# A change to a kernel

A Trainium2 kernel in Tile. Each change is traced through the code before it is run; then its result is given, and at the end why.

## The inputs

From the reference program:

~~~python
D_MODEL = 1024
BATCH = 1
SEQ = 256
DEPTH = 2
GRID_W = 64
CTX_LEN = 256
HEAD_DIM = 64
FOURIER_GROUPS = 4
FOURIER_GROUP_CH = 64
FOURIER_W = FOURIER_GROUPS * FOURIER_GROUP_CH
G_HEADS = 8
G_KV = 2
G_GROUP = G_HEADS // G_KV
W_HEADS = 4
W_KV = 2
W_GROUP = W_HEADS // W_KV
WINDOW = 128
Q_BLOCK = 128
N_BRANCH = 3
SPLIT_SIZES = (FOURIER_W,
               G_HEADS * HEAD_DIM, G_KV * HEAD_DIM, G_KV * HEAD_DIM,
               W_HEADS * HEAD_DIM, W_KV * HEAD_DIM, W_KV * HEAD_DIM,
               N_BRANCH * D_MODEL)
IN_W = sum(SPLIT_SIZES)
ROPE_THETA = 10000.0
N_EXPERTS = 16
CAPACITY_FACTOR = 2
EXPERT_FF = D_MODEL
EPS = 1e-6
NEG_INF = -1e30
MEM_LEN = 256
RMS_EPS = 1e-6
ROPE_THETA_2 = 500000.0
ROPE_FRACTION = 4
MOBA_HEADS = 6
MOBA_DIM = 64
MOBA_BLOCK = 256
MOBA_TOPK = 3
MOBA_Q_BLOCK = 64
DIFF_HEADS = 4
DIFF_QK_DIM = 32
DIFF_V_DIM = 64
SB_HEADS = 6
SB_DIM = 64
XATTN_HEADS = 4
XATTN_DIM = 128
MOBA_W = MOBA_HEADS * MOBA_DIM
SB_W = SB_HEADS * SB_DIM
def setup_inputs(seed=0):
    out = dict(first_inputs(seed))
    for name, value in second_inputs(seed + 1).items():
        if name != "x":
            out[name + "_2"] = value
    return out
def setup_inputs(seed=0):
    import zlib
    import numpy as np
    out = dict(_drawn_inputs(seed))
    spreads = {}
    factors = {'b_ada': 3.779,
     'norm1_g': 4.07,
     'q_norm_g': 8.0,
     'k_norm_g': 8.0,
     'sink': 8.0,
     'norm2_g': 2.988,
     'attn_norm_g_2': 3.559,
     'diff_lambda_q1_2': 4.236,
     'diff_lambda_k1_2': 4.689,
     'diff_head_norm_g_2': 8.0,
     'xattn_norm_g_2': 8.0,
     'mem_norm_g_2': 8.0,
     'final_norm_g_2': 2.734}
    for name, (base, spread) in spreads.items():
        noise = np.random.default_rng([zlib.crc32(name.encode()), seed]).standard_normal(out[name].shape)
        drawn = base * np.exp(spread * noise) if base else spread * noise
        out[name] = __import__('jax').numpy.asarray(drawn.astype(out[name].dtype))
    for name, factor in factors.items():
        out[name] = (out[name] * factor).astype(out[name].dtype)
    return out
~~~

## The kernel

This version passes the check below. Parts that the changes do not touch are left out, as marked.

~~~python
import heapq
import math
from contextlib import ExitStack, contextmanager
import numpy as np
import concourse.bacc as bacc
import concourse.bass as bass
import concourse.tile as tile
from concourse import mybir
from concourse.bass_utils import run_bass_kernel_spmd
F32 = mybir.dt.float32
F32R = mybir.dt.float32r
BF16 = mybir.dt.bfloat16
# ... lines 13 to 22 left out
C_STRICT = C_IOTA + 32
C_KEEP = C_STRICT + 128
C_TRI = C_KEEP
C_BAND = C_TRI + 128
C_SUF = C_BAND + 128
C_INV = C_SUF + 128
C_DFT = C_INV + 24
# ... lines 30 to 39 stand in the diff
SHARED = {"PT": ("Vx", "Vc", "kf")}
MIXED = ("HH", "HL", "OH", "OL", "QA", "QB", "KX", "KC", "DFT", "G0", "G1", "XC")
PSUM_TAGS = ("lin", "aux", "acc")
O_LF, O_GQ, O_GK, O_GV, O_WQ, O_WK, O_WV, O_GATE = 0, 256, 768, 896, 1024, 1280, 1408, 1536
def constants():
    c = np.zeros((128, C_END), np.float32)
    c[:, C_ID:C_ID + 128] = np.eye(128)
# ... lines 47 to 52 left out
    for g in range(2):
        s = slice(64 * g, 64 * g + 64)
# ... lines 55 to 60 left out
    cs = np.cos(ang.astype(np.float64)).astype(np.float32)
    sn = np.sin(ang.astype(np.float64)).astype(np.float32)
    cd = np.repeat(cs, 2, axis=1)
# ... lines 64 to 80 left out
for _name, _w in (("c", 16), ("b_ada", 96), ("norm1_g", 16), ("norm2_g", 16), ("attn_norm_g_2", 16), ("xattn_norm_g_2", 16),
                  ("mem_norm_g_2", 16), ("final_g", 8), ("b2p", 32), ("norm2p", 16), ("gqk", 256), ("sink", 8), ("hng", 128), ("w_router", 256)):
    SMALL[_name] = (SMALL_KEEP, _w)
    SMALL_KEEP += _w
def extras(f):
# ... lines 86 to 90 left out
    parts = [cols(c)] + [cols(f[k]) for k in ("b_ada", "norm1_g", "norm2_g", "attn_norm_g_2", "xattn_norm_g_2", "mem_norm_g_2", "final_g")]
    b2 = f["b_ada"].reshape(2, 6, 1024)[:, 3:5]
# ... lines 93 to 98 left out
def reduction_pieces():
    from fractions import Fraction
    two_pi = Fraction(62831853071795864769252867665590057683943387987502, 10 ** 49)
    M, Q = [], []
    rest, lsb = two_pi * 4096, Fraction(2) ** 8
    for _ in range(8):
        p = round(rest / lsb) * lsb
        M.append(float(p))
        rest, lsb = rest - p, lsb / 128
    rest, lsb = two_pi, Fraction(2) ** -9
    for _ in range(3):
# ... lines 110 to 112 left out
    return M, Q
class Buffer:
    def __init__(self, make, row=0, after=None):
        self.make, self.row, self.after = make, row, after
        self.tile = None
        self.seen, self.ops = [], []
    def get(self):
        if self.tile is None:
# ... lines 121 to 128 left out
    def rearrange(self, *a, **k):
        return View(self.buf, self.ap.rearrange(*a, **k))
# ... lines 131 to 141 left out
class Plan:
    UNITS = ("tensor", "scalar", "vector", "gpsimd", "sync")
    class Unit:
        def __init__(self, plan, u, eng):
            self.plan, self.u, self.eng = plan, u, eng
        def __getattr__(self, name):
            fn = getattr(self.eng, name)
            def call(*args, **kw):
                self.plan.add([(self.u, name, fn, args, kw)])
            return call
    def __init__(self, nc):
        self.bass = nc
        for u, name in enumerate(self.UNITS):
# ... lines 155 to 162 left out
    def joined(self, cost=None):
        self.joint = []
        yield
        if cost is not None:
# ... lines 167 to 235 left out
        self.add([(self.UNITS.index(u), name, getattr(getattr(self.bass, u), name), args, kw) for u, name, args, kw in calls])
    def add(self, calls):
# ... lines 238 to 244 left out
        for write, group in ((False, ins), (True, outs)):
            for v in group:
# ... lines 247 to 250 left out
                for e in v.buf.seen:
                    j, q0, q1, m, wr = e
                    hit = (write or wr) and q0 < p1 and p0 < q1 and m & bits
                    if hit and j != i:
                        deps.add(j)
# ... lines 256 to 261 left out
                if not found and v.buf.after is not None:
# ... lines 263 to 273 left out
        if self.joint is not None:
# ... lines 275 to 281 left out
    def graph(self):
        n = len(self.ops)
        succ = [[] for _ in range(n)]
# ... lines 285 to 294 left out
    def run_list(self, succ, alts, prio, back=False):
# ... lines 296 to 300 left out
        for js in succ:
            for j, _ in js:
# ... lines 303 to 305 left out
        unit = [-1] * n
        free = [0.0] * 5
        avail = [[] for _ in range(5)]
        wait = [[] for _ in range(5)]
# ... lines 310 to 315 left out
        while left:
            bt, bu = None, -1
            for u in range(5):
                a, w = avail[u], wait[u]
                while a and unit[a[0][1]] >= 0:
                    pop(a)
                while w and unit[w[0][1]] >= 0:
                    pop(w)
                t = free[u] if a else max(free[u], w[0][0]) if w else None
                if t is not None and (bt is None or t < bt):
                    bt, bu = t, u
            w, a = wait[bu], avail[bu]
            while w and w[0][0] <= bt:
                i = pop(w)[1]
                if unit[i] < 0:
# ... lines 331 to 335 left out
            if bank is not None:
# ... lines 337 to 347 left out
            start[i], unit[i] = bt, bu
            free[bu] = end
            if bank is not None:
# ... lines 351 to 359 left out
        return start, unit
    def order(self, rounds=8):
        n = len(self.ops)
        succ = self.graph()
        back = [[] for _ in range(n)]
# ... lines 365 to 371 left out
        for r in range(rounds):
# ... lines 373 to 376 left out
            if best is None or end < best[0]:
# ... lines 378 to 380 left out
            bk, _ = self.run_list(back, fixed, [-e for e in fin], True)
# ... lines 382 to 384 left out
    def issue(self):
        order, unit = self.order()
        for i in order:
            for fn, args, kw in self.ops[i][unit[i]]:
# ... lines 389 to 392 left out
class Net:
    def __init__(self, tc, A, out, ctx, dbg=None, stop=None):
        self.tc, self.nc, self.A, self.out = tc, Plan(tc.nc), A, out
        self.dbg, self.stop = dbg or {}, stop
        self.sp = ctx.enter_context(tc.tile_pool(name="g", bufs=1))
        self.pp = ctx.enter_context(tc.tile_pool(name="pp", bufs=1, space=bass.MemoryType.PSUM))
        self.bufs, self.turn = {}, {}
# ... lines 400 to 406 stand in the diff
            return self.slot(SHARED[tag][i % len(SHARED[tag])])
        if tag in PARTS:
            o, n = PARTS[tag]
            return self.slot("M")[:, o:o + n]
        n, count = BUFS[tag]
        i = self.turn.get(tag, 0)
# ... lines 413 to 416 left out
        if old is None or tag in MIXED:
            pool, name = self.pp if psum else self.sp, f"{key}_{i}"
            old = self.bufs[key] = Buffer(lambda: pool.tile([128, n], F32, name=name, tag=key), 0 if psum else n, old)
        return View(old, bass.AP(self.A["consts"].tensor, 0, [[n, 128], [1, n]]))
    def t(self, shape, dt, tag):
        n = math.prod(shape[1:])
        v = self.slot(tag)[:shape[0], :n]
        if dt != F32:
            v = v.bitcast(dt)
        if len(shape) > 2:
            k = "abcde"[:len(shape) - 1]
            v = v.rearrange("p (%s) -> p %s" % (" ".join(k), " ".join(k)), **dict(zip(k, shape[1:])))
        return v
# ... lines 430 to 438 left out
    def acc_ps(self):
        return self.slot("acc")
    def dump(self, key, src, idx):
        if key in self.dbg:
            self.nc.sync.dma_start(self.dbg[key][idx], src)
    def wslot(self):
        if self.wonce:
            tag = self.wonce.pop(0)
        else:
            tag = self.wring[self.wseq % len(self.wring)]
            self.wseq += 1
        return self.t([128, BUFS[tag][0] // 1024 * 1024], F32, tag)
    def wload(self, src, k0, nk, c0, ncol):
        t = self.wslot()
        nk = min(nk, t.shape[1] // ncol)
        v = t[:, :nk * ncol].rearrange("p (k c) -> p k c", k=nk)
        self.nc.sync.dma_start(v, src[k0 * 128:(k0 + nk) * 128, c0:c0 + ncol].rearrange("(k p) c -> p k c", p=128))
        self.loads.append(self.nc.last())
        return v
    def wload_pair(self, src, kk):
        t = self.wslot()
        n = 1 if kk % 2 else min(2, t.shape[1] // 1024)
        v = t[:, :n * 1024]
        rows = src[kk // 2 * 256:kk // 2 * 256 + 256, :]
        if n == 2:
            self.nc.sync.dma_start(v, rows.rearrange("(p j) c -> p (j c)", j=2))
        else:
            self.nc.sync.dma_start(v, rows.rearrange("(p j) c -> p j c", j=2)[:, kk % 2])
# ... lines 467 to 473 stand in the diff
        self.step(len(self.bg))
    def wsplit(self, w):
        wh = self.t([128, w.shape[1]], F32R, "wh")
        wl = self.t([128, w.shape[1]], F32R, "wl")
        self.copy(wh, w)
        self.binary(wl, w, wh.bitcast(F32), ALU.subtract)
# ... lines 480 to 488 left out
    def affine(self, out, x, scale, bias=None):
        if bias is None:
            return self.scaled(out, x, scale)
        self.nc.either(("scalar", "activation", (out, x, AF.Identity), {"bias": bias, "scale": scale}),
                       ("vector", "tensor_scalar", (), dict(out=out, in0=x, scalar1=scale, scalar2=bias, op0=ALU.mult, op1=ALU.add)))
    def mm3(self, o, xh, xl, wh, wl, first, last):
        nc = self.nc
        nc.tensor.matmul(o, xh, wh, start=first, stop=False)
        nc.tensor.matmul(o, xh, wl, start=False, stop=False)
        nc.tensor.matmul(o, xl, wh, start=False, stop=last)
    def split_stream(self, src, blocks, K, order, width=512):
        for c0 in blocks:
            slots = {}
            for kc in order:
                if kc // 4 not in slots:
                    k0 = kc // 4 * 4
                    slots[kc // 4] = self.wload(src, k0, min(4, K - k0), c0, width)
                    self.step()
                yield self.wsplit(slots[kc // 4][:, kc % 4])
    def linear(self, hi, lo, src, c0, ncols, evac, K=8, order=None, width=512):
        order = order or list(range(K))
        blocks = list(range(c0, c0 + ncols, width))
        ws = self.split_stream(src, blocks, K, order, width)
        for n0 in blocks:
            ps = [self.lin_ps() for _ in range(2)]
            for kc in order:
                wh, wl = next(ws)
                for t in range(2):
                    s = slice(t * 128, t * 128 + 128)
# ... lines 518 to 520 left out
    def linear_T(self, hi, lo, src, c0, evac, K=8, n=4):
        nc = self.nc
        ps = [self.lin_ps() for _ in range((n + 1) // 2)]
        ws = self.split_stream(src, [c0], K, list(range(K)), 128 * n)
        for kc in range(K):
            wh, wl = next(ws)
            for c in range(n):
                o = ps[c // 2][:, (c % 2) * 256:(c % 2) * 256 + 256]
                cs = slice(c * 128, c * 128 + 128)
                st = kc == 0 and c % 2 == 0
                nc.tensor.matmul(o, wh[:, cs], hi[:, kc, :], start=st, stop=False, skip_group_check=True)
                nc.tensor.matmul(o, wl[:, cs], hi[:, kc, :], start=False, stop=False, skip_group_check=True)
                nc.tensor.matmul(o, wh[:, cs], lo[:, kc, :], start=False, stop=kc == K - 1, skip_group_check=True)
# ... lines 534 to 537 left out
    def rstd(self, ssq, n, width, tag="sm"):
        nc = self.nc
        r = self.t([128, n], F32, tag)
        nc.gpsimd.tensor_scalar(out=r, in0=ssq, scalar1=1.0 / width, scalar2=EPS, op0=ALU.mult, op1=ALU.add)
        nc.gpsimd.tensor_tensor(out=r, in0=r, in1=self.mhalf[:, :n], op=ALU.pow)
        return r
    def rms(self, x, out):
        nc = self.nc
        for t in range(2):
            ssq = self.small(1, "ssq")
            if out[t] is x[t]:
# ... lines 549 to 557 left out
    def to_T(self, xn, a, b, hi=None, lo=None, full=None):
        nc = self.nc
        for c2 in range(0, 8, 2):
# ... lines 561 to 565 left out
            for c in range(2):
                ch = c2 + c
                sc = a[:, ch:ch + 1]
                bi = b[:, ch:ch + 1] if b is not None else None
                if hi is not None:
                    self.affine(hi[:, ch, :], v[:, c], sc, bi)
# ... lines 572 to 574 left out
                self.affine(f, v[:, c], sc, bi)
                if hi is not None:
                    self.binary(lo[:, ch, :], f, hi[:, ch, :].bitcast(F32), ALU.subtract)
    def split_T(self, src, hi, lo, c4):
        nc = self.nc
        for t in range(2):
            ps = self.aux_ps()
            v = ps.rearrange("p (c t) -> p c t", c=4)
            for c in range(4):
                nc.tensor.transpose(v[:, c], src[t][:, (c4 + c) * 128:(c4 + c + 1) * 128], self.ident)
            s = slice(t * 128, t * 128 + 128)
# ... lines 586 to 598 left out
    def split_evac(self, hi, lo, ps, scale=1.0):
        self.scaled(hi, ps, scale)
        self.sub_scaled(lo, ps, hi, scale)
    def sml(self, name, o=0, n=None):
        a, w = SMALL[name]
        return self.small_t[:, a + o:a + o + (w if n is None else n)]
    def setup(self):
        nc, A = self.nc, self.A
# ... lines 607 to 611 left out
        tmp = self.t([128, 2048], F32, "OL")
# ... lines 613 to 620 left out
        self.scT = self.persist([128, 8, 32], F32, "scT")
        nc.vector.memset(self.scT, 0.0)
        cc = self.sml("c").rearrange("p (k s) -> p k s", s=2)
        ct = self.t([128, 8, 2], F32, "sm")
        nc.scalar.activation(ct, cc, AF.Tanh, scale=0.5)
        nc.vector.scalar_tensor_tensor(out=ct, in0=ct, scalar=1.0, in1=cc, op0=ALU.add, op1=ALU.mult)
        nc.vector.tensor_scalar(out=self.scT[:, :, 0:2], in0=ct, scalar1=0.5, scalar2=None, op0=ALU.mult)
        self.mhalf = self.persist([128, 16], F32, "mhalf")
        nc.vector.memset(self.mhalf, -0.5)
# ... lines 630 to 635 stand in the diff
        self.B2 = [self.persist([128, 2, 8], F32, f"B2_{l}") for l in range(2)]
        self.stmp = tmp
    def setup2(self):
        nc, A = self.nc, self.A
        tmp = self.stmp
        ctmp = tmp[:, 0:C_DFT - C_KEEP]
        nc.sync.dma_start(ctmp, A["consts"][:, C_KEEP:C_DFT])
        lq = tmp[:, 896:1152]
        nc.sync.dma_start(lq, A["small"][:, SMALL_KEEP:])
        lq = lq.rearrange("p (a l d) -> p a l d", a=4, l=2)
        posi = tmp[:, 1152:1154].bitcast(I32)
# ... lines 647 to 657 left out
        self.gqk = self.sml("gqk").rearrange("p (a l d) -> p a l d", a=2, l=2)
        self.sink = self.sml("sink")
        self.nsink = self.persist([128, 8], F32, "nsink")
        nc.vector.tensor_scalar(out=self.nsink, in0=self.sink, scalar1=-1.0, scalar2=None, op0=ALU.mult)
        hg = self.sml("hng").rearrange("p (l d) -> p l d", l=2)
        self.hng = hg
        self.nlam = self.persist([128, 2], F32, "nlam")
        dots = tmp[:, 1156:1160].rearrange("p (a b) -> p a b", a=2)
        for i in range(2):
            nc.vector.tensor_tensor(out=lq[:, 2 * i], in0=lq[:, 2 * i], in1=lq[:, 2 * i + 1], op=ALU.mult)
            nc.vector.tensor_reduce(out=dots[:, i], in_=lq[:, 2 * i], axis=AX.X, op=ALU.add)
        nc.scalar.activation(dots, dots, AF.Exp)
        for l in range(2):
            li = self.lam_init(l)
            nc.vector.tensor_tensor(out=self.nlam[:, l:l + 1], in0=dots[:, 1, l:l + 1], in1=dots[:, 0, l:l + 1], op=ALU.subtract)
            nc.vector.tensor_scalar(out=self.nlam[:, l:l + 1], in0=self.nlam[:, l:l + 1], scalar1=-li, scalar2=None, op0=ALU.add)
            nc.vector.tensor_scalar(out=hg[:, l], in0=hg[:, l], scalar1=0.5 * (1.0 - li), scalar2=None, op0=ALU.mult)
        pos = tmp[:, 1416:1418]
        nc.vector.tensor_copy(pos, posi)
        ang, k1, k2, r, a3 = (tmp[:, 1420 + 24 * i:1444 + 24 * i].rearrange("p (t f) -> p t f", t=2) for i in range(5))
        for t in range(2):
            nc.vector.tensor_scalar(out=ang[:, t], in0=ctmp[:, C_INV - C_KEEP:C_INV - C_KEEP + 12], scalar1=pos[:, t:t + 1], scalar2=None, op0=ALU.mult)
        M, Q = reduction_pieces()
        MAGIC = 12582912.0
        ts, stt = nc.vector.tensor_scalar, nc.vector.scalar_tensor_tensor
        def sub(out, src, k, piece):
            stt(out=out, in0=k, scalar=-piece, in1=src, op0=ALU.mult, op1=ALU.add)
        ts(out=k1, in0=ang, scalar1=1.0 / (2 * math.pi * 4096), scalar2=MAGIC, op0=ALU.mult, op1=ALU.add)
        ts(out=k1, in0=k1, scalar1=-MAGIC, scalar2=None, op0=ALU.add)
        sub(r, ang, k1, M[0])
        sub(r, r, k1, M[1])
        sub(r, r, k1, M[2])
        sub(a3, r, k1, M[3])
        ts(out=k2, in0=a3, scalar1=1.0 / (2 * math.pi), scalar2=MAGIC, op0=ALU.mult, op1=ALU.add)
        ts(out=k2, in0=k2, scalar1=-MAGIC, scalar2=None, op0=ALU.add)
        sub(r, r, k2, Q[0])
        sub(r, r, k1, M[3])
        sub(r, r, k1, M[4])
        sub(r, r, k2, Q[1])
        ts(out=a3, in0=k1, scalar1=-M[7], scalar2=None, op0=ALU.mult)
        sub(a3, a3, k1, M[6])
        sub(a3, a3, k2, Q[2])
        sub(a3, a3, k1, M[5])
        nc.vector.tensor_tensor(out=r, in0=r, in1=a3, op=ALU.add)
        PI = 3.1415925
        ts(out=k1, in0=r, scalar1=math.pi / 2, scalar2=None, op0=ALU.add)
# ... lines 704 to 718 left out
    def ada_units(self, l, rs):
        nc = self.nc
        src = self.A["w_ada"][l]
        units = []
        for r in rs:
            box = {}
            def unit(r=r, k=0, box=box):
                if k == 0:
                    box["ps"] = self.acc_ps()
                ps = box["ps"]
                w = self.wload(src, k, 1, r * 2048, 2048)
                with nc.joined():
                    for g in range(4):
                        nc.tensor.matmul(ps[32 * g:32 * g + 32, :], self.scT[:, k, :], w[:, 0, 512 * g:512 * g + 512],
                                         start=k == 0, stop=k == 7, skip_group_check=True)
                if k == 7:
# ... lines 735 to 740 stand in the diff
        for h in range(2):
            ps = self.acc_ps()
            for kk in range(0, 8, 2):
                w = self.wslot().rearrange("p (b k c) -> p b k c", b=2, k=2)
                for b in range(2):
                    c0 = 1024 * b + 512 * h
                    nc.sync.dma_start(w[:, b], self.A["w_ada"][0][kk * 128:kk * 128 + 256, c0:c0 + 512].rearrange("(k p) c -> p k c", p=128))
                    self.loads.append(nc.last())
                for k in range(2):
                    with nc.joined():
                        for g in range(4):
                            nc.tensor.matmul(ps[32 * g:32 * g + 32, 0:256], self.scT[:, kk + k, :], w[:, g // 2, k, g % 2 * 256:g % 2 * 256 + 256],
                                             start=kk + k == 0, stop=kk + k == 7, skip_group_check=True)
# ... lines 754 to 761 left out
            for b in range(2):
                cs = slice(8 * b + 4 * h, 8 * b + 4 * h + 4)
                for s in range(2):
                    nc.vector.tensor_tensor(out=mod[:, cs, s].rearrange("p (g i) -> p g i", g=2), in0=v[:, b, :, :, s],
                                            in1=bcol[:, cs].rearrange("p (g i) -> p g i", g=2), op=ALU.add)
            cs = slice(4 * h, 4 * h + 4)
            for s in range(2):
                nc.vector.scalar_tensor_tensor(out=self.A1[0][:, 0, s, cs], in0=mod[:, 8 + 4 * h:12 + 4 * h, s], scalar=1.0,
                                               in1=self.sml("norm1_g", 4 * h, 4), op0=ALU.add, op1=ALU.mult)
                nc.vector.tensor_copy(self.B1[0][:, 0, s, cs], mod[:, cs, s])
    def ada_finish(self, l, r, ps):
# ... lines 773 to 778 left out
            nc.tensor.transpose(v[:, i], ev[:, i * 128:i * 128 + 128], self.ident)
        if r:
            self.ada_pairs(l, r, ev)
        mod = self.modT[l]
        bcol = self.sml("b_ada", 48 * l, 48)
        for s in range(2):
            o = mod[:, r * 16:r * 16 + 16, s].rearrange("p (g i) -> p g i", g=4)
# ... lines 786 to 792 stand in the diff
                nc.vector.tensor_copy(self.B1[l][:, 0, s, :], mod[:, 0:8, s])
            if r == 1 and s == 0:
                pt = self.aux_ps()
                nc.tensor.transpose(pt[:16, 0:128], mod[:, 16:24, :].rearrange("p c s -> p (c s)"), self.ident)
                row = self.t([16, 128], F32, "S2")
                self.scaled(row, pt[:16, 0:128], 0.5)
                nc.sync.dma_start(self.A["gates"][l], row)
            if r == 2:
                nc.vector.scalar_tensor_tensor(out=self.A1[l][:, 1, s, :], in0=mod[:, 32:40, s], scalar=1.0,
                                               in1=self.sml("norm2_g", 8 * l, 8), op0=ALU.add, op1=ALU.mult)
                nc.vector.tensor_copy(self.B1[l][:, 1, s, :], mod[:, 24:32, s])
    def ada_pairs(self, l, r, ev):
# ... lines 805 to 810 left out
        g0 = 2 if r == 1 else 0
        b = self.sml("b2p", 16 * l + 8 * (r - 1), 8).rearrange("p (g i) -> p g i", g=2)
        gain = self.sml("norm2p", 8 * l, 8)
        for s in range(2):
            o = (self.B2 if r == 1 else self.A2)[l][:, s, :]
            nc.vector.tensor_tensor(out=o.rearrange("p (g i) -> p g i", g=2), in0=v[:, g0:g0 + 2, :, s], in1=b, op=ALU.add)
            if r == 2:
                nc.vector.scalar_tensor_tensor(out=o, in0=o, scalar=1.0, in1=gain, op0=ALU.add, op1=ALU.mult)
    def gate_bcast(self, l, s, first, tag="gb", scale=1.0):
        nc = self.nc
        g = self.t([128, D], F32, tag)
        for h in range(2):
            ps = self.aux_ps()
            for c in range(4):
                ch = first + h * 4 + c
                nc.tensor.matmul(ps[:, c * 128:c * 128 + 128], self.modT[l][:, ch, s:s + 1].to_broadcast([128, 128]),
# ... lines 827 to 829 left out
    def load_tables(self, l):
        nc = self.nc
        d = self.t([128, C_END - C_DFT], F32, "DFT")
# ... lines 833 to 837 left out
        for a, (r, g) in enumerate(((0, 0), (1, 0), (2, 1), (3, 1))):
# ... lines 839 to 849 left out
    def rope_apply(self, out, z, ct, st, H):
# ... lines 851 to 858 left out
        self.binary(out, out, t2, ALU.add)
    def head_rstd(self, z, H, d=64):
# ... lines 861 to 864 left out
        nc.vector.tensor_reduce(out=ss, in_=sq.rearrange("p (h d) -> p h d", h=H), axis=AX.X, op=ALU.add)
        return self.rstd(ss, H, d)
    def stack(self, f, t, q=None, k=None):
        nc = self.nc
        n = f.shape[1] // 2
        ps = self.aux_ps()
# ... lines 871 to 873 left out
        s = slice(t * 128, t * 128 + 128)
        halves = (slice(0, 64), slice(64, 128))
        for j in range(2):
            src = ps[halves[j], :n * 128].rearrange("p (c q) -> p c q", c=n)
            if k is None:
                hi, lo = q[halves[0], j::2, s], q[halves[1], j::2, s]
                self.split_evac(hi, lo, src)
            else:
                own, other = (k[halves[a], :, j::2, s] for a in (j, 1 - j))
                self.split_evac(own[:, 0], own[:, 1], src)
                self.copy(other.rearrange("p a c q -> p (a c) q"), own.rearrange("p a c q -> p (a c) q").bitcast(F32))
    def softmax_tile(self, ps, width, out, sink=None):
# ... lines 886 to 888 left out
        if sink is not None:
# ... lines 890 to 893 left out
        nc.scalar.activation(out, ps, AF.Exp, bias=nm, scale=1.0, accum_out=rs)
        if sink is not None:
# ... lines 896 to 898 left out
            nc.vector.tensor_tensor(out=rs2, in0=rs, in1=es, op=ALU.add)
# ... lines 900 to 903 left out
    def pipeline(self, stages, n, gap):
        last = max(lag for _, lag in stages)
# ... lines 906 to 909 left out
    def attention(self, l, qA, qB, kTs, Vs, oh, ol):
        nc = self.nc
        nk = len(kTs)
        W = 256 * nk
# ... lines 914 to 916 left out
        def scores(i):
# ... lines 918 to 923 left out
            for j in range(nk):
                o = ps[:, j * 256:j * 256 + 256]
                lastm = mask and j == 1
                nc.tensor.matmul(o, q, kTs[j][:, 0, kv, :], start=j == 0, stop=False, skip_group_check=True)
                nc.tensor.matmul(o, q, kTs[j][:, 1, kv, :], start=False, stop=not lastm, skip_group_check=True)
            if mask:
                o = ps[:, 384:512] if qt == 0 else ps[:, 256:384]
                nc.tensor.matmul(o, self.identb, self.trib if qt == 0 else self.bandb, start=False, stop=True, skip_group_check=True)
# ... lines 932 to 936 left out
            ri = self.softmax_tile(ps[:, :W], W, P[:, :W], si)
            self.scaled(P[:, :W], P[:, :W], ri)
# ... lines 939 to 1016 left out
        ps = [self.lin_ps() for _ in range(2)]
# ... lines 1018 to 1062 left out
    def dense(self, l, s, x, hi, lo, z, front=None, tail=None):
        nc, A = self.nc, self.A
# ... lines 1065 to 1076 left out
        box = {}
# ... lines 1078 to 1090 left out
        def branches(n):
# ... lines 1092 to 1096 left out
            ks = [(0, 0, wf[:, 0]), (0, 1, wf[:, 1])] + [(1, 2 + k, wg[:, k]) for k in range(4)] + [(2, 6, wf[:, 2]), (2, 7, wf[:, 3])]
            ps = None
            for i, (b, kc, w) in enumerate(ks):
                first = i == 0 or ks[i - 1][0] != b
# ... lines 1101 to 1125 left out
        def evx(t, n0, ps):
            tmp = self.t([128, 512], F32, "S2")
# ... lines 1128 to 1138 left out
        ps = self.aux_ps()
# ... lines 1140 to 1146 left out
        ps = self.aux_ps()
# ... lines 1148 to 1159 left out
        ps = self.aux_ps()
# ... lines 1161 to 1174 left out
        ps = self.aux_ps()
# ... lines 1176 to 1178 left out
    def moe(self, l, streams, mid=None):
        nc, A = self.nc, self.A
# ... lines 1181 to 1190 left out
        def gather(g):
            xg = self.t([128, 8, 4, TK], F32, ("HH", "HL")[g % 2] if S == 2 else "S4")
            for i, (x, s, xn, aff, code) in enumerate(streams):
                xp = [a.rearrange("p (a q j) -> p a j q", a=4, j=2) for a in xn]
                pm = chosen(code, g).rearrange("p t e c -> p t (e c)")
                for c4 in range(0, 8, 4):
# ... lines 1197 to 1201 left out
                    for c in range(4):
                        ch = c4 + c
                        o = xg[:, ch, :, i * 32:i * 32 + 32]
                        src = ps[:, c * 128:c * 128 + 128].rearrange("p (e c) -> p e c", e=4)
                        av, bv = self.A2[l][:, s, ch:ch + 1], self.B2[l][:, s, ch:ch + 1]
                        self.affine(o, src, av, bv)
            return xg
        tws, g2, pts = [], [], []
        def choice_weights():
            pt = self.t([128, S, 4, 256], F32R, "KX")
            pts.append(pt)
            for i, (x, s, xn, aff, code) in enumerate(streams):
                tw = self.t([128, 4], F32, "tw%d" % s)
                tws.append(tw)
                for g in range(4):
# ... lines 1217 to 1222 left out
                    for t in range(2):
                        nc.tensor.matmul(ps[:, 256:258], pm[:, t].rearrange("p e c -> p (e c)"), self.ones2,
                                         start=t == 0, stop=t == 1, skip_group_check=True)
# ... lines 1226 to 1234 left out
        def scatter(g, Y):
            for i in reversed(range(S)):
                x, s, xn, aff, code = streams[i]
# ... lines 1238 to 1248 left out
                for t in range(2):
                    st = pts[0][:, i, g, t * 128:t * 128 + 128]
                    for n in range(2):
                        ps = self.aux_ps()
                        for a in ys[n]:
                            nc.tensor.matmul(ps, st if g < 3 else st.bitcast(F32), a, start=a is ys[n][0], stop=a is ys[n][-1])
                        sl = slice(n * 512, n * 512 + 512)
                        nc.vector.tensor_tensor(out=x[t][:, sl], in0=ps, in1=x[t][:, sl], op=ALU.add)
        def mm(src, stat, last=False):
            ps = self.lin_ps()
            kk = 0
            while kk < 8:
                w = self.wload_pair(src, kk)
                for k in range(w.shape[1]):
                    kc = kk + k
                    with nc.joined():
                        for j in range(NG):
                            nc.tensor.matmul(ps[j * TK:(j + 1) * TK, :CW], stat(kc), w[:, k, j * CW:(j + 1) * CW],
                                             start=kc == 0, stop=kc == 7, skip_group_check=True)
# ... lines 1268 to 1273 left out
        for g in range(4):
# ... lines 1275 to 1277 left out
            for e4 in range(4):
# ... lines 1279 to 1302 left out
                rows = slice(e4 * 32, e4 * 32 + 32)
# ... lines 1304 to 1311 left out
                if g < 3 and e4 == 3 or e == 14:
                    weigh(g, Y, slice(0, 128 if g < 3 else 96))
                if e == 8 and mid is not None:
# ... lines 1315 to 1321 left out
    def mem_norm(self, l):
        m = self.t([128, 2, D], F32, "Z0")
# ... lines 1324 to 1326 left out
        self.mh = self.hilo("G0", "G1")
        self.to_T(mt, self.sml("mem_norm_g_2", 8 * l, 8), None, *self.mh)
    def mem_kv(self, l):
        nc, A = self.nc, self.A
# ... lines 1331 to 1337 left out
    def first(self):
        nc, A = self.nc, self.A
        xs = self.x
        self.routed = {}
        self.wring = ["G0", "G1", "KX", "QA", "OH", "KC"]
        self.ada_first()
        self.wring = ["W"]
# ... lines 1345 to 1350 left out
            nc.sync.dma_start(self.x[t], A["x"][0, t * 128:t * 128 + 128, :])
        self.setup2()
        self.load_tables(0)
        hi, lo = self.hilo("HH", "HL")
        self.norm1(0, 1, self.xc, self.z_tiles(), hi, lo)
        self.bg, self.bgrate = self.ada_units(0, (1, 2)), 1
        self.dense(0, 1, self.xc, hi, lo, self.z_tiles(1536))
# ... lines 1358 to 1364 stand in the diff
        self.mem_kv(1)
        if self.stop == "dense0":
            return True
        q = self.t([128, 2, D], F32, "QA")
        self.route(0, 0, xs, [q[:, t] for t in range(2)], "HH")
# ... lines 1370 to 1376 stand in the diff
        if self.stop == "moe0":
            return True
        g = self.t([128, 2, D], F32, "G0")
        ch, cl = self.hilo("OH", "OL")
        self.norm1(1, 1, self.xc, [g[:, t] for t in range(2)], ch, cl)
        zc = [self.t([128, 512], F32, "S4") for t in range(2)]
        hi, lo = self.hilo("HH", "HL")
        self.context_kv(ch, cl, zc)
        self.norm1(1, 0, xs, self.z_tiles(), hi, lo)
        self.load_tables(1)
        self.kTc = self.t([128, 2, 4, 256], F32R, "KC")
        self.Vc = self.t([128, 2, 4, 64], F32, "Vc")
        def ctx_prep():
            for t in range(2):
                def cols(o, H, z=zc[t]):
# ... lines 1392 to 1398 stand in the diff
            return True
# ... lines 1400 to 1406 stand in the diff
        return self.stop == "moe1"
    def square_sum(self, x, out):
        junk = self.t([128, D], F32, "S4")
        self.nc.scalar.activation(junk, x, AF.Square, accum_out=out)
    def final_norm(self, x, gain, dst):
        nc = self.nc
        g = self.t([128, D], F32, "KC")
# ... lines 1414 to 1421 left out
    def between_blocks(self, gain, gcol, hi, lo):
# ... lines 1423 to 1425 left out
        nc.vector.tensor_tensor(out=a, in0=self.sml("final_g"), in1=gcol, op=ALU.mult)
# ... lines 1427 to 1430 left out
        ys = self.t([128, 2, D], F32, "KC")
# ... lines 1432 to 1438 left out
        for _ in range(2):
# ... lines 1440 to 1449 left out
        ps = self.aux_ps()
# ... lines 1451 to 1456 left out
    def silu(self, g):
# ... lines 1458 to 1460 left out
        nc.vector.scalar_tensor_tensor(out=g, in0=e, scalar=1.0, in1=g, op0=ALU.add, op1=ALU.mult)
    def partial_rope(self, z, cs, t, H, w):
# ... lines 1463 to 1466 left out
        nc.gpsimd.tensor_tensor(out=t1, in0=z[:, :, 0:w], in1=cs[:, 0, t, :].unsqueeze(1).to_broadcast([128, H, w]), op=ALU.mult)
        for j in range(2):
            nc.vector.tensor_tensor(out=t2[:, :, j * h:(j + 1) * h], in0=z[:, :, (1 - j) * h:(2 - j) * h],
                                    in1=cs[:, 1, t, j * h:(j + 1) * h].unsqueeze(1).to_broadcast([128, H, h]), op=ALU.mult)
        nc.vector.tensor_tensor(out=z[:, :, 0:w], in0=t1, in1=t2, op=ALU.add)
    def causal_P(self, ps, first=None):
# ... lines 1473 to 1476 left out
        for qt, sl in ((0, slice(0, 128)), (1, slice(128, 384))):
# ... lines 1478 to 1482 left out
    def causal_mask(self, ps):
        self.nc.tensor.matmul(ps.rearrange("p (a b) -> p a b", a=2)[:, :, 0:128], self.identb,
                              self.trib.unsqueeze(1).to_broadcast([128, 2, 128]), start=False, stop=True, skip_group_check=True)
    def pair_scores(self, pair, out):
        pss = [self.aux_ps() for _ in pair]
        n = len(pair[0])
        with self.nc.joined(sum(3 * (m.stop - m.start) * 0.45 for _, m, _ in out)):
            for i, (o, m, st) in enumerate(out):
                for a in range(n):
                    for ps, terms in zip(pss, pair):
                        mov, sta = terms[a]
                        self.nc.tensor.matmul(ps[:, o], sta[:, st], mov[:, m], start=i == 0 and a == 0, stop=a == n - 1, skip_group_check=True)
        return pss
    def causal_scores(self, terms):
        nc = self.nc
        ps = self.aux_ps()
        for qt in range(2):
            o = ps[:, 0:128] if qt == 0 else ps[:, 128:384]
            for a, (q, k) in enumerate(terms):
                nc.tensor.matmul(o, q[:, qt * 128:qt * 128 + 128], k[:, :128 * (qt + 1)],
                                 start=qt == 0 and a == 0, stop=False, skip_group_check=True)
# ... lines 1504 to 1513 left out
    def pv3(self, PT, V, po, c0):
        nc = self.nc
        nc.tensor.matmul(po[:, 0, c0:c0 + 64], PT[:, 0:128], V(0), start=True, stop=True, skip_group_check=True)
        nc.tensor.matmul(po[:, 1, c0:c0 + 64], PT[:, 128:256], V(0), start=True, stop=False, skip_group_check=True)
        nc.tensor.matmul(po[:, 1, c0:c0 + 64], PT[:, 256:384], V(1), start=False, stop=True, skip_group_check=True)
    def po_ps(self):
        return self.acc_ps().rearrange("p (q c) -> p q c", q=2)
    def pair_out(self, c, PT, v, g, mh, ml):
        nc = self.nc
        po = self.acc_ps()[:, 0:256]
        for kc, q in ((0, slice(0, 256)), (1, slice(128, 256))):
            with nc.joined():
                for j in range(2):
                    d = (2 * c + j) * 64
                    nc.tensor.matmul(po[64 * j:64 * j + 64, q], v[:, kc, d:d + 64], PT[j][:, 0:256] if kc == 0 else PT[j][:, 256:384],
                                     start=kc == 0, stop=kc == 1, skip_group_check=True)
# ... lines 1530 to 1533 left out
    def head_terms(self, q, k, h):
        r, c = slice(64 * (h % 2), 64 * (h % 2) + 64), h // 2
        return [(q[r, a, c, :], k[r, b, c, :]) for a, b in ((0, 0), (0, 1), (1, 0))]
    def moba_in(self, hi, lo, w_in, r, R):
        zm = self.t([128, 2, 768], F32, "Z1")
        vg = self.t([128, 2, 2, 384], F32, "G1")
# ... lines 1540 to 1544 left out
    def moba(self, z, v, g, mh, ml):
# ... lines 1546 to 1548 left out
        for t in range(2):
            self.partial_rope(z[:, t].rearrange("p (h d) -> p h d", h=12), self.cs16, t, 12, 16)
            for a, dst, scale in ((0, q, 0.125), (1, k, 1.0)):
# ... lines 1552 to 1554 left out
                s = slice(t * 128, t * 128 + 128)
# ... lines 1556 to 1577 left out
    def diff(self, l, z, mg):
# ... lines 1579 to 1581 left out
        sc = 32 ** -0.5
        for t in range(2):
            v = z[t][:, 0:512].rearrange("p (h d) -> p h d", h=16)
            self.partial_rope(v, self.cs8, t, 16, 8)
            for isk, dst in ((0, qT), (1, kT)):
                src = v[:, 8 * isk:8 * isk + 8]
# ... lines 1588 to 1688 left out
        ps = self.acc_ps()[:, :b.shape[-1]]
        for _ in range(n):
# ... lines 1691 to 1695 left out
        nc, A = self.nc, self.A
# ... lines 1697 to 1740 left out
        nc, A = self.nc, self.A
# ... lines 1742 to 1781 left out
def build(nc, A, out, dbg=None, stop=None):
# ... lines 1783 to 1796 left out
def kernel(**inputs):
# ... lines 1798 to 1800 left out
    A = {k: nc.dram_tensor(k, v.shape, mybir.dt.from_np(v.dtype), kind="ExternalInput").ap() for k, v in feed.items()}
# ... lines 1802 to 1806 left out
~~~

## The check

Each version is built for the chip and then run in the instruction-level simulator with its race detector on. The run must end, and the outputs must be finite and agree with the reference within bounds. A version can fail by a data race, a semaphore race, a deadlock, NaN or inf, wrong values, a read of memory that it has not written, or a refusal by the build. The simulator fills memory that was never written with NaN and refuses most reads of bytes that still belong to an earlier tile. Tile gives a tile its slot at its first write; tiles of one tag take their slots in the order in which the code first writes them, while other ready work may be reordered; a deadlock over slots is found when the kernel is built.

## Change 1, to the kernel above

~~~diff
--- before.py
+++ after.py
@@ -30,10 +30,10 @@
 C_CH = C_DFT + 258
 C_ROPE = C_CH + 384
 C_END = C_ROPE + 512
-BUFS = {"W": (2048, 6), "HH": (2048, 1), "HL": (2048, 1), "OH": (2048, 1), "OL": (2048, 1), "Z0": (2048, 1), "Z1": (2048, 1),
+BUFS = {"W": (2048, 5), "HH": (2048, 1), "HL": (2048, 1), "OH": (2048, 1), "OL": (2048, 1), "Z0": (2048, 1), "Z1": (2048, 1),
         "QA": (2048, 1), "QB": (1024, 1), "KX": (2048, 1), "KC": (2048, 1), "G0": (2048, 1), "G1": (2048, 1), "XC": (2048, 1),
         "DFT": (2048, 1), "S4": (1024, 3), "S2": (512, 5), "wh": (512, 3), "wl": (512, 3), "gb": (1024, 1),
-        "M": (2304, 1),
+        "M": (2304, 1), "ac": (512, 4),
         "aff0": (32, 1), "aff1": (32, 1), "code0": (32, 1), "code1": (32, 1), "tw0": (4, 1), "tw1": (4, 1), "sm": (16, 24), "rt": (2, 2), "lg": (32, 2),
         "lin": (512, 3), "aux": (512, 4), "acc": (512, 1)}
 PARTS = {"Vx": (0, 512), "Vc": (512, 512), "ropeg": (1024, 512), "kf": (1536, 384), "pr1": (1920, 192), "pr2": (2112, 192)}
@@ -400,7 +400,7 @@
         self.wring, self.wonce = ["W"], []
         self.wseq = 0
         self.loads = []
-        self.bg, self.bgrate = [], 0
+        self.bg, self.bgrate, self.due = [], 0, 0.0
     def slot(self, tag):
         if tag in SHARED:
             i = self.turn[tag] = self.turn.get(tag, -1) + 1
@@ -467,7 +467,11 @@
         self.loads.append(self.nc.last())
         return v.rearrange("p (k c) -> p k c", k=n)
     def step(self, n=None):
-        for _ in range(self.bgrate if n is None else n):
+        if n is None:
+            self.due += self.bgrate
+            n = int(self.due)
+            self.due -= n
+        for _ in range(n):
             if self.bg:
                 self.bg.pop(0)()
     def flush(self):
@@ -630,6 +634,7 @@
         self.ones2 = self.persist([128, 2], F32, "ones2")
         nc.vector.memset(self.ones2, 1.0)
         self.modT = [self.persist([128, 48, 2], F32, f"modT{l}") for l in range(2)]
+        nc.vector.memset(self.modT[1], 0.0)
         self.A1 = [self.persist([128, 2, 2, 8], F32, f"A1_{l}") for l in range(2)]
         self.B1 = [self.persist([128, 2, 2, 8], F32, f"B1_{l}") for l in range(2)]
         self.A2 = [self.persist([128, 2, 8], F32, f"A2_{l}") for l in range(2)]
@@ -735,6 +740,69 @@
                     self.ada_finish(l, r, ps)
             units += [lambda unit=unit, k=k: unit(k=k) for k in range(8)]
         return units
+    def ada_sums(self, r):
+        nc = self.nc
+        src = self.A["w_ada"][1]
+        box = {}
+        def on_vector(w, s, ks, acc, first):
+            for k in ks:
+                sc = self.scT[:, k, s:s + 1]
+                if k == first:
+                    nc.vector.tensor_scalar(out=acc, in0=w[:, k % 4], scalar1=sc, scalar2=None, op0=ALU.mult)
+                else:
+                    nc.vector.scalar_tensor_tensor(out=acc, in0=w[:, k % 4], scalar=sc, in1=acc, op0=ALU.mult, op1=ALU.add)
+        def on_gpsimd(w, s, ks, acc, tmp):
+            for k in ks:
+                nc.gpsimd.tensor_scalar(out=tmp if k else acc, in0=w[:, k % 4], scalar1=self.scT[:, k, s:s + 1], scalar2=None, op0=ALU.mult)
+                if k:
+                    nc.gpsimd.tensor_tensor(out=acc, in0=acc, in1=tmp, op=ALU.add)
+        def unit(g, h):
+            if g == 0 and h == 0:
+                box["ps"] = self.acc_ps()
+            if h == 0:
+                box["a"] = [self.t([128, 512], F32, "ac") for s in range(3)]
+            a, b, tmp = box["a"]
+            w = self.wload(src, 4 * h, 4, r * 2048 + 512 * g, 512)
+            ks = range(4 * h, 4 * h + 4)
+            if r == 0:
+                on_vector(w, 0, ks, a, 0)
+                on_gpsimd(w, 1, ks, b, tmp)
+            elif h == 0:
+                on_gpsimd(w, 0, ks, b, tmp)
+            else:
+                on_vector(w, 0, ks, a, 4)
+                nc.vector.tensor_tensor(out=a, in0=a, in1=b, op=ALU.add)
+            if h:
+                self.ada_block(r, g, (a, b)[:1 if r else 2], box["ps"])
+            if h and g == 3:
+                self.ada_done(r, box["ps"])
+        return [lambda g=g, h=h: unit(g, h) for g in range(4) for h in range(2)]
+    def ada_block(self, r, g, acc, ps):
+        for s, a in enumerate(acc):
+            for i in range(4):
+                o = (4 * g + i) * 4 + 2 * s
+                self.nc.tensor.matmul(ps[:, o:o + 2], a[:, 128 * i:128 * i + 128], self.ones2, start=True, stop=True, skip_group_check=True)
+        g0 = g - (2 if r == 1 else 0)
+        if r and g0 in (0, 1):
+            e = acc[0].rearrange("p (a q j) -> p a j q", a=2, j=2)
+            for i in range(4):
+                o = 64 + (4 * g0 + i) * 4
+                self.nc.tensor.matmul(ps[:, o:o + 2], e[:, i // 2, i % 2], self.ones2, start=True, stop=True, skip_group_check=True)
+    def ada_done(self, r, ps):
+        nc = self.nc
+        mod = self.modT[1]
+        bcol = self.sml("b_ada", 48, 48)
+        cs = slice(r * 16, r * 16 + 16)
+        v = ps[:, 0:64].rearrange("p (i s w) -> p i s w", s=2, w=2)
+        for s in range(1 if r else 2):
+            nc.vector.tensor_tensor(out=mod[:, cs, s], in0=v[:, :, s, 0], in1=bcol[:, cs], op=ALU.add)
+        if r:
+            o = (self.B2 if r == 1 else self.A2)[1][:, 0, :]
+            pairs = ps[:, 64:96].rearrange("p (i w) -> p i w", w=4)[:, :, 0]
+            nc.vector.tensor_tensor(out=o, in0=pairs, in1=self.sml("b2p", 16 + 8 * (r - 1), 8), op=ALU.add)
+            if r == 2:
+                nc.vector.scalar_tensor_tensor(out=o, in0=o, scalar=1.0, in1=self.sml("norm2p", 8, 8), op0=ALU.add, op1=ALU.mult)
+        self.ada_scales(1, r, (0,) if r else (0, 1))
     def ada_first(self):
         nc = self.nc
         mod, bcol = self.modT[0], self.sml("b_ada", 0, 16)
@@ -786,7 +854,11 @@
             i0 = pt.rearrange("p (i g w) -> p g i w", i=4, g=4)[:, :, :, s]
             b = bcol[:, r * 16:r * 16 + 16].rearrange("p (g i) -> p g i", g=4)
             nc.vector.tensor_tensor(out=o, in0=i0, in1=b, op=ALU.add)
-        for s in range(2):
+        self.ada_scales(l, r, (0, 1))
+    def ada_scales(self, l, r, streams):
+        nc = self.nc
+        mod = self.modT[l]
+        for s in streams:
             if r == 0:
                 nc.vector.scalar_tensor_tensor(out=self.A1[l][:, 0, s, :], in0=mod[:, 8:16, s], scalar=1.0,
                                                in1=self.sml("norm1_g", 8 * l, 8), op0=ALU.add, op1=ALU.mult)
@@ -1358,7 +1430,7 @@
         nc.chains.append([0, 2] + ctx + ada[:8] + self.loads[:2] + ada[8:16] + self.loads[2:3] + ada[16:] + self.loads[3:4])
         hi, lo = self.hilo("HH", "HL")
         self.norm1(0, 0, xs, self.z_tiles(), hi, lo)
-        self.bg, self.bgrate = self.ada_units(1, (0,)), 1
+        self.bg, self.bgrate = self.ada_sums(0), 0.5
         xt = [self.t([128, D], F32, "S4") for t in range(2)]
         self.dense(0, 0, xs, hi, lo, self.z_tiles(1536), lambda: self.route(0, 1, self.xc, xt, "OH"),
                    lambda: self.mem_norm(1))
@@ -1370,7 +1442,7 @@
         kc = self.t([128, 2, D], F32, "KC")
         xnc = self.rms(self.xc, [kc[:, t] for t in range(2)])
         self.wonce = ['HL', 'KX', 'S4', 'S4']
-        self.wring = ["DFT", "M", "W", "W", "W", "W", "W", "W", "Z1", "OH", "OL", "Z0", "G0", "G1"]
+        self.wring = ["DFT", "M", "W", "W", "W", "W", "W", "Z1", "OH", "OL", "Z0", "G0", "G1"]
         self.wseq = 0
         self.moe(0, [(xs, 0) + self.routed[0], (self.xc, 1, xnc) + self.routed[1][1:]])
         self.wring = ["W"]
@@ -1392,7 +1464,7 @@
                     o -= O_GK if o < O_WK else O_WK - 256
                     return z[:, o:o + H * 64].rearrange("p (h d) -> p h d", h=H)
                 self.heads_prep(1, 1, cols, t, self.kTc, self.Vc, None, None)
-        self.bg, self.bgrate = self.ada_units(1, (1, 2)), 1
+        self.bg, self.bgrate = self.ada_sums(1) + self.ada_sums(2), 0.9
         self.dense(1, 0, xs, hi, lo, self.z_tiles(1536), ctx_prep, lambda: self.mem_norm(0))
         self.mem_kv(0)
         if self.stop == "dense1":
@@ -1400,7 +1472,7 @@
         q = self.t([128, 2, D], F32, "QA")
         self.route(1, 0, xs, [q[:, t] for t in range(2)], "HH")
         self.wonce = ['XC', 'KX', 'S4', 'QB']
-        self.wring = ["DFT", "M", "KC", "W", "W", "W", "W", "W", "W", "Z1", "OH", "OL", "HL", "HH", "Z0", "G0", "G1"]
+        self.wring = ["DFT", "M", "KC", "W", "W", "W", "W", "W", "Z1", "OH", "OL", "HL", "HH", "Z0", "G0", "G1"]
         self.wseq = 0
         self.moe(1, [(xs, 0) + self.routed[0]])
         self.wring = ["W"]
~~~

### Trace

1. The hunks in order.
   - `BUFS`: "W" goes from 6 to 5 slots of 2048 floats, and a new tag "ac" gets 4 slots of 512 floats. PSUM tags are unchanged.
   - `__init__`: adds `self.due`.
   - `step`: accumulates a fractional rate.
   - `setup`: memset of `modT[1]` to 0.
   - New `ada_sums`, `ada_block` and `ada_done`: layer 1 modulation on Vector and GpSimd, with small matmuls into the "acc" bank, columns 0:96.
   - `ada_finish`: its tail is factored into `ada_scales(l, r, streams)`.
   - `first`: `ada_sums(0)` at rate 0.5, and `ada_sums(1) + ada_sums(2)` at 0.9. Two `wring` lists lose one "W".

2. Space. One W slot is 2048·4 = 8192 bytes per partition. Four "ac" slots are 4·512·4 = 8192 bytes. The net growth is 0 bytes, and both sizes are whole multiples of 128 bytes. Closed.

3. `step`. At rate 1, `due` is 1.0, n = 1 and `due` returns to 0, so the `ada_units(0, (1, 2))` window is as before. At 0.5 a unit runs on every second call: unit 1 at call 2, unit 8 at call 16. At 0.9 the first call runs nothing, the second (1.8) runs one, call 9 reaches unit 8, call 10 unit 9 and call 18 unit 16. `flush` passes `len(self.bg)` explicitly and skips `due`. A leftover below 1 carries over, and with an empty `bg` the loop does nothing. No unit is lost, only delayed.

4. Loads. `self.wload(src, 4 * h, 4, r * 2048 + 512 * g, 512)`: a W slot has 2048 floats, so `nk = min(4, 2048 // 512)` = 4. Rows 512h to 512h+511 land as `w[:, k % 4]`, with row k·128+p on partition p. The last column is 2·2048+512·3+511 = 6143, inside 6·1024. Could a 1024-float S4 slot be handed out and give nk = 2? `wonce` with S4 is set only before `moe`; in the two dense windows `wring` is `["W"]`. The printed `step` calls are in `split_stream` and `flush`, so a unit runs on W slots there.

5. Sums for r = 0.
   - Stream 0, h=0, k=0: `tensor_scalar` writes `a` and k=1..3 add. At h=1, k=4..7 never equals `first` = 0, so all four add.
   - Stream 1 on GpSimd: k=0 writes `b` through `tmp if k else acc`; later k write `tmp`, then add it.
   - Every buffer is written before it is read.

   Sums for r = 1, 2.
   - h=0 fills `b` with k=0..3.
   - h=1 calls `on_vector(w, 0, ks, a, 4)`, so k=4 writes `a` and 5..7 add; then `a += b`.
   - All eight chunks are counted once. `scT[:, k, s:s+1]` is the [128,1] silu value of stream s, written in `setup`.

6. Operand legality. The GpSimd instructions touch `w`, `scT`, `b` and `tmp`, all SBUF; the Trainium skill's PSUM page bars GpSimd only from PSUM. Vector operands all start at partition 0, so the skill's different-quadrant hang on the VectorE page does not arise. The in-place `acc` operands coincide exactly, not partially.

7. "ac" rotation. Three slots are taken per g: g=0 gets 0,1,2; g=1 gets 3,0,1; g=2 gets 2,3,0; g=3 gets 1,2,3. Does g=1's use of slot 0 meet g=0's matmul reading `a`? "ac" is not in `MIXED`, so `self.bufs[key]` returns the same Buffer, and `hit = (write or wr) and ...` makes the later write depend on the earlier read. h=0 and h=1 share `box["a"]`, with no other "ac" request between them. Closed.

8. PSUM writes. For block g and chunk i, `o = (4 * g + i) * 4 + 2 * s`: the first is 0, a middle one (g=2, i=1, s=0) is 36, and the last (g=3, i=3, s=1) is 62, covering 62:64. Pair columns run from 64 to 94, in one 512-column bank. Each matmul has `start=True, stop=True`. Does a later start destroy an earlier column? The Trainium skill's PSUM page says only bits are cleared and data stays, and no group here accumulates across matmuls, so every finished column survives. The result is the sum over partitions p of acc[p, 128i+m], placed on partition m, as `modT` needs.

9. Reads in `ada_done`. `v[:, :, s, 0]` reads column 4·i+2·s for 16 chunks. For r > 0 only s = 0 is read, and those columns were written for all g. `pairs` reads 64+4·i for i = 0..7, written when g0 is 0 or 1: g = 2, 3 for r = 1 (channels 3072..4095, the shift) and g = 0, 1 for r = 2 (4096..5119, the scale). Pair index 4·g0+i with a = i//2, j = i%2 gives channel g0·512+a·256+2q+j, the order of the gather's `"p (a q j) -> p a j q"` with ch = 2a+j. It agrees.

10. Skipped stream 1 of layer 1. `mod[:, 16:24, :]` is transposed with both streams; its s = 1 half now comes from the memset, so no NaN enters. `A1[1][:, 1, 1]`, `A2[1][:, 1]` and `B2[1][:, 1]` stay unwritten. `moe(1, [(xs, 0) + ...])` and `dense(1, 0, ...)` use stream 0; the context calls `norm1(1, 1, ...)` and `heads_prep(1, 1, ...)` belong to the r = 0 scales, written for both streams. For r = 0, `ada_scales(1, 0, (0, 1))` fills both.

11. `ada_scales` order. For r = 2, B1 uses `mod[:, 24:32]`, written by r = 1, whose units come first in the list. The old `ada_finish` passes `(0, 1)`, so layer 0 is unchanged.

12. The shared "acc" bank. A window holds `box["ps"]` across several calls. Could another `acc_ps()` user write columns 0:96 in the middle? The old layer 0 window of r = 1 and 2 held the bank over calls 1 to 8 and 9 to 16 of a dense and would have lost its sums the same way; the new windows cover calls 2 to 16, 2 to 9 and 10 to 18. The seam after call 8 and calls 17 to 18 are new cover. Beside `ada_units` and `ada_sums`, the printed users are `ada_first`, the second program's `po_ps` and `pair_out`, and line 1689, none of which is shown being called inside dense. The attention output lines are left out, so this is not fully closed.

13. W with five slots. A tile held over five later W requests would be overwritten, ordered but with wrong values. `split_stream` uses its slot for four chunks before its next load, with at most one unit load between at these rates, and a unit uses its load at once. `wf` and `wg` in `branches` are loaded in left-out lines; their hold is unseen. The chain names only `self.loads[:4]`, which is under five. In `moe` the lists carry five "W" and each `wload_pair` result is used at once.

14. Timing of the gates row. `gates[1]` is written at call 9 instead of call 8 of dense. Its reader is in left-out lines; the residual gate belongs to the evacuation that follows the branches, and nothing printed reads it that early.

15. Weighing. Arithmetic, indices, space, bank semantics and first writes all close. The riskiest new access is the read of `mod[:, 16:24, :]` with stream 1 never computed, closed by `nc.vector.memset(self.modT[1], 0.0)`. The remaining doubts are the unseen W holds and the longer "acc" windows, either of which would show as wrong values. The forecast is a pass.

Verdict before the run: it passes the check (chance of passing: 77 in 100).

### Result

The version passed the check. It also gave the right result on a Trainium2 chip.

## Why change 1 passed

A near version produced NaN or inf:

~~~text
NonfiniteError: aux0_0_177 has 1024 nan elements, 50%
~~~

From that version to this one:

~~~diff
--- before.py
+++ after.py
@@ -635,4 +635,5 @@
         nc.vector.memset(self.ones2, 1.0)
         self.modT = [self.persist([128, 48, 2], F32, f"modT{l}") for l in range(2)]
+        nc.vector.memset(self.modT[1], 0.0)
         self.A1 = [self.persist([128, 2, 2, 8], F32, f"A1_{l}") for l in range(2)]
         self.B1 = [self.persist([128, 2, 2, 8], F32, f"B1_{l}") for l in range(2)]
~~~

The change computes only stream 0 for r = 1 and 2: `ada_done` writes `mod[:, cs, s]` for `s in range(1 if r else 2)`. Yet `ada_scales` still transposes both streams, `mod[:, 16:24, :].rearrange("p c s -> p (c s)")`, into `pt[:16, 0:128]`. The easiest break is therefore a read of the uncomputed half. `nc.vector.memset(self.modT[1], 0.0)` in `setup` supplies it: the stream-1 columns of `mod[:, 16:24, :]` stay zeros, and `ada_done` later overwrites its stream-0 columns.

The near version differs by that line alone. Its message, `aux0_0_177 has 1024 nan elements, 50%`, fits exactly: 16 rows of 128 are 2048 elements, and the 8 stream-1 rows are 1024 of them. The message names an aux buffer, and `pt` comes from `self.aux_ps()`; that this is the very instruction is likely, on the count. In the kernel before the change, `ada_finish` wrote both streams (`for s in range(2)`), which protected the same transpose.

The deciding rule is the checker's: memory never written holds NaN. The chip result covers the version with the memset; no chip run of the near version is shown. The other new reads hold because the sums start with a write, and every small matmul has `start=True, stop=True`, so no PSUM column needs accumulation across matmuls.

The trace in hindsight. The forecast was right. Step 10 decided it: it names the transpose of `mod[:, 16:24, :]` and the memset that fills its stream-1 half; the near run confirms both. One count in step 3 is false even with no leftover: repeated adding of 0.9 in floating point leaves `due` just below 1 at call 10, so that call runs nothing and unit 9 runs at call 11. The last window in step 12 would then cover calls 11 to 18, not 10 to 18; unit 8 at call 9 and unit 16 at call 18 stand. Step 3's "At 0.9 the first call runs nothing" assumes no leftover `due`; a carry of 0.5 would make 1.4 and run one unit. The number of earlier calls is not printed, so the call counts built on it in steps 12 and 14 rest on a guess. Steps 12, 13 and 14 also rest on left-out lines: other "acc" users in dense, the hold of `wf` and `wg`, and the reader of `gates[1]`. The pass settles those doors for this checker, and the chip run returned right values.

To carry over. When a change stops computing one half of a persistent tile, list every instruction that still reads the whole tile, such as a transpose over both streams, and find the line that writes the skipped half before that read.
